# A change to a kernel

A Trainium2 kernel in raw Bass. Each change is traced through the code before it is run; then its result is given, and at the end why.

## The inputs

From the reference program:

~~~python
D_MODEL = 1024
BATCH = 1
SEQ = 512
DEPTH = 2
CHUNK = 64
D_PLE = 256
N_GROUPS = 4
GROUP_W = D_MODEL // N_GROUPS
HEAD_DIM = 64
N_HEADS_GROUP = GROUP_W // HEAD_DIM
D_FF = 2816
NORM_EPS = 1e-6
CONV_W = 4
LRU_C = 8.0
FOX_BLOCK = 128
RW_DECAY_RANK = 64
RW_A_RANK = 64
RW_GATE_RANK = 128
RW_IN_W = 3 * GROUP_W + RW_DECAY_RANK + RW_A_RANK + RW_GATE_RANK
RW_OFFSETS = (GROUP_W, 2 * GROUP_W, 3 * GROUP_W, 3 * GROUP_W + RW_DECAY_RANK,
              3 * GROUP_W + RW_DECAY_RANK + RW_A_RANK)
RW_GN_EPS = 64e-5
SW_WINDOW = 128
SW_WINDOW_CHUNKS = SW_WINDOW // CHUNK
SW_KV_HEADS = 2
KV_W = SW_KV_HEADS * HEAD_DIM
IN_WIDTHS = (GROUP_W, GROUP_W,
             GROUP_W, GROUP_W, GROUP_W, N_HEADS_GROUP,
             GROUP_W, GROUP_W, GROUP_W,
             RW_DECAY_RANK, RW_A_RANK, RW_GATE_RANK,
             GROUP_W, KV_W, KV_W)
D_IN = sum(IN_WIDTHS)
IN_OFFSETS = tuple(int(o) for o in np.cumsum(IN_WIDTHS)[:-1])
~~~

The reference program's inputs, by name, type and shape:

~~~text
x: float32 [1, 512, 1024]
p: float32 [2, 1, 512, 256]
ffn1_pre: float32 [2, 1024]
ffn1_post: float32 [2, 1024]
ffn1_wg: float32 [2, 1024, 2816]
ffn1_wu: float32 [2, 1024, 2816]
ffn1_wd: float32 [2, 2816, 1024]
mix_pre: float32 [2, 1024]
mix_post: float32 [2, 1024]
w_in: float32 [2, 1024, 2820]
lru_conv_w: float32 [2, 4, 256]
lru_conv_b: float32 [2, 256]
lru_wa: float32 [2, 4, 64, 64]
lru_ba: float32 [2, 256]
lru_wx: float32 [2, 4, 64, 64]
lru_bx: float32 [2, 256]
lru_lambda: float32 [2, 256]
fox_fb: float32 [2, 4]
rw_mu: float32 [2, 1024]
rw_w0: float32 [2, 256]
rw_w2: float32 [2, 64, 256]
rw_a0: float32 [2, 256]
rw_a2: float32 [2, 64, 256]
rw_g2: float32 [2, 128, 256]
rw_kk: float32 [2, 256]
rw_ka: float32 [2, 256]
rw_rk: float32 [2, 4, 64]
rw_ln_g: float32 [2, 256]
rw_ln_b: float32 [2, 256]
sw_sinks: float32 [2, 4]
grp_gain: float32 [2, 1024]
w_out: float32 [2, 1024, 1024]
ffn2_pre: float32 [2, 1024]
ffn2_post: float32 [2, 1024]
ffn2_wg: float32 [2, 1024, 2816]
ffn2_wu: float32 [2, 1024, 2816]
ffn2_wd: float32 [2, 2816, 1024]
pe_pre: float32 [2, 1024]
pe_wg: float32 [2, 1024, 1024]
pe_wp: float32 [2, 256, 1024]
pe_post: float32 [2, 1024]
~~~

## The kernel

This version passes the check below. Parts that the changes do not touch are left out, as marked.

~~~python
from contextlib import ExitStack
import numpy as np
import concourse.bass as bass
from concourse import mybir
F32 = mybir.dt.float32
F32R = mybir.dt.float32r
ALU = mybir.AluOpType
ACT = mybir.ActivationFunctionType
AX = mybir.AxisListType
P = 128
SEQ = 512
TB = SEQ // P
D = 1024
KD = D // P
DFF = 2816
KF = DFF // P
DEPTH = 2
GW = 256
NH = 4
HD = 64
DPLE = 256
UNIT = 2048
UP_STEPS = KF // 2
DOWN = KF // 2
FFN_UNITS = 2 * UP_STEPS + DOWN
# ... lines 26 to 37 left out
CH = 64
NCH = SEQ // CH
# ... lines 40 to 53 left out
CST = {}
_at = 0
for _n, _w in (("ident", 128), ("ones", 128), ("bones", 128), ("causal", 128), ("band", 256), ("tri", 128),
# ... lines 57 to 59 left out
NCST = _at
NCST_F32 = CST["mask4"]
# ... lines 62 to 67 left out
LAYER_SEMS = ["small_in", "raw0", "raw1", "hi_done", "lo_done", "unit_done", "sq_ready", "stat_mm", "ysq_rdy", "ysq_sum", "stat_post", "norm_sd",
        "norm_r", "norm_rstd", "rstd_used", "h_f", "h_hi_rdy", "h_rdy", "x_upd", "x_pool", "y_scaled", "sq_pair", "silu_done",
        "act_f", "act_hi_rdy", "act_rdy", "down_d", "y_evac", "dve_step", "act_step", "tile_evac",
        "wf_rdy", "f_mm", "f_t", "f_tr", "f_y", "f_ln", "f_lf", "c_mm", "c_rdy", "cb_mm", "cb_rdy",
        "lam_e", "lam_sp", "lru_xc", "lru_mm", "lru_gt", "lru_a", "lru_t", "lru_s", "lru_poly", "lru_th",
        "lru_y", "at_s", "at_sc", "at_max", "at_es", "at_exp", "at_p", "at_tr", "at_pt", "at_pv",
        "at_y", "z_mixed", "rw_tanh", "rw_lora", "rw_gates", "rw_cum", "rw_E", "rw_kkr", "rw_sqk", "rw_ss",
        "rw_nrm", "rw_ops", "rw_bonus", "rw_tr", "rw_tok", "rw_bon", "rw_A", "rw_am", "rw_xl", "rw_P",
        "rw_Pe", "rw_TP", "rw_updw", "rw_updt", "rw_av", "rw_avE", "rw_m1", "rw_m1E", "rw_vp", "rw_vpE", "rw_u",
        "rw_usb", "rw_x", "rw_s", "rw_y", "rw_yE", "rw_mean", "rw_ym", "rw_ysq", "rw_var", "rw_sd", "rw_kn", "rw_knb", "rw_gs", "rw_gsb",
        "rw_done", "p_in", "p_hi", "p_rdy", "pt_mm", "gate_rdy", "grp_sq", "grp_sum", "grp_mm", "grp_sd", "grp_r",
        "grp_rstd"]
ATT_UNITS = 2 * NH * TB
ATT_TICKS = 3 + ATT_UNITS + 4
R_PREP = 4
DENSE = ["R"] * 7
# ... lines 84 to 90 stand in the diff
class Buffers:
    pass
class Semaphores:
    pass
def make_semaphores(make):
    s = Semaphores()
    s.in_cst, s.in_masks, s.out_dma = make("in_cst"), make("in_masks"), make("out_dma")
    s.in_x = [make(f"in_x{n}") for n in range(KD // 2)]
    s.of_layer = [make(name) for name in LAYER_SEMS]
    (s.small_in, s.raw0, s.raw1, s.hi_done, s.lo_done, s.unit_done, s.sq_ready,
     s.stat_mm, s.ysq_rdy, s.ysq_sum, s.stat_post, s.norm_sd, s.norm_r, s.norm_rstd, s.rstd_used, s.h_f,
     s.h_hi_rdy, s.h_rdy, s.x_upd, s.x_pool, s.y_scaled, s.sq_pair, s.silu_done, s.act_f, s.act_hi_rdy, s.act_rdy,
     s.down_d, s.y_evac, s.dve_step, s.act_step, s.tile_evac, s.wf_rdy, s.f_mm, s.f_t, s.f_tr,
     s.f_y, s.f_ln, s.f_lf, s.c_mm, s.c_rdy, s.cb_mm,
     s.cb_rdy, s.lam_e, s.lam_sp, s.lru_xc, s.lru_mm, s.lru_gt, s.lru_a,
     s.lru_t, s.lru_s, s.lru_poly, s.lru_th, s.lru_y, s.at_s,
# ... lines 107 to 111 left out
     s.rw_vpE, s.rw_u, s.rw_usb, s.rw_x, s.rw_s, s.rw_y, s.rw_yE, s.rw_mean,
# ... lines 113 to 115 left out
     s.grp_rstd) = s.of_layer
    return s
def host_constants():
    c = np.zeros((P, NCST), np.float32)
    i = np.arange(P)
    c[:, CST["ident"]:CST["ident"] + P] = np.eye(P)
    c[:, CST["ones"]:CST["ones"] + P] = 1
    same = (i[:, None] // CH) == (i[None, :] // CH)
# ... lines 124 to 134 left out
    first = (i[:, None] // CH) * CH + CH
    c[:, CST["band"]:CST["band"] + 2 * P] = np.where((w[None] >= first) & (w[None] < first + P), 0, NEG)
    c[:, CST["tri"]:CST["tri"] + P] = i[:, None] <= i[None, :]
    c[:, CST["reset"]:CST["reset"] + SEQ] = (np.arange(SEQ) % CH != 0)[None]
    c[:, CST["cols"]:CST["cols"] + 4] = np.array([EPS, GN_EPS, 1.0, 0.0], np.float32)[None]
    return c
def build(nc, x_in, p_in, units, small, consts, out):
    ctx = ExitStack()
    with ctx:
        def sb(name, shape, dt=F32):
            return ctx.enter_context(nc.sbuf_tensor(name, shape, dt))
        x = sb("x", [P, KD, SEQ])
        raw = sb("raw", [P, 2, UNIT])
        whi = sb("whi", [P, 2, UNIT], F32R)
        wlo = sb("wlo", [P, 2, UNIT], F32R)
        scr = sb("scr", [P, 4, SEQ])
        sm = sb("sm", [P, NSMALL])
        cst = sb("cst", [P, NCST_F32])
        masks = sb("masks", [P, NCST - NCST_F32], mybir.dt.bfloat16)
        sd = sb("sd", [P, 4 * TB])
# ... lines 155 to 161 stand in the diff
            return nc.alloc_sbuf_tensor_at(name, [P] + shape, dt, offset=base + 4 * tile_offset)
        HALF, TOP = 16 * SEQ, 38 * SEQ + 16
        h_hi, h_lo = at("h_hi", 0, [KD, SEQ], F32R), at("h_lo", 8 * SEQ, [KD, SEQ], F32R)
        y_ffn = at("y_ffn", 0, [KD, SEQ])
        act_hi = at("act_hi_t", HALF, [KF, SEQ], F32R)
        act_lo = at("act_lo_t", HALF + KF * SEQ, [KF, SEQ], F32R)
        y_mix, gate = at("y_mix", HALF, [KD, SEQ]), at("gate", HALF + 8 * SEQ, [KD, SEQ])
        ysq = [at("ysq_ffn", HALF, [KD, SEQ]), at("ysq", HALF + 16 * SEQ, [KD, SEQ])]
        p_raw = at("p_raw", 8 * SEQ, [2, SEQ])
        p_hi, p_lo = at("p_hi", 10 * SEQ, [2, SEQ], F32R), at("p_lo", 12 * SEQ, [2, SEQ], F32R)
        o = HALF
        z = at("z", o, [8, SEQ + 1]); o += 8 * (SEQ + 1)
        lg = at("lg", o, [2, SEQ]); o += 1024
        fq = at("fq", o, [2, SEQ]); o += 1024
        fk = at("fk", o, [2, SEQ]); o += 1024
        fv = at("fv", o, [TB, GW]); o += 1024
        sq = at("sq", o, [2, SEQ]); o += 1024
        sk = at("sk", o, [SEQ]); o += 512
        sv = at("sv", o, [TB, 2 * HD]); o += 512
        lx = at("lx", o, [2, SEQ + 3]); o += 2 * (SEQ + 3)
        assert o <= TOP
        def rt(name, tile, shape=None):
            return at(name, TOP + tile * SEQ, shape or [SEQ])
        kr = rt("kr", 0, [2, SEQ])
        e1, e3, e2, bg, kg, nrm, bon, gg = (rt(n, 2 + i) for i, n in enumerate(
            ("e1", "e3", "e2", "bg", "kg", "nrm", "bon", "gg")))
        tok = rt("tok", 10, [4, TB, P])
        st = rt("st", 0, [NCH, HD])
        m1, av, us, yr, vp = rt("m1", 3), rt("av", 4, [8, HD]), rt("us", 5, [8, HD]), rt("yr", 6), rt("vp", 7, [8, HD])
        gsd, ym = rt("gsd", 4), rt("ym", 7)
        am = at("am", 0, [8, 4, P])
        tm, wm, xl, pm = (at(n, 4096 + 1024 * i, [8, P]) for i, n in enumerate(("tm", "wm", "xl", "pm")))
        xc, gr, gi, la, lth = (rt(n, 14 + i) for i, n in enumerate(("xc", "gr", "gi", "la", "lth")))
        cb, prob, probT = rt("cb", 14, [2, SEQ]), rt("prob", 16, [3, SEQ]), rt("probT", 19, [2, SEQ])
        gsq = rt("gsq", 14, [6, SEQ])
        psum = ctx.enter_context(nc.psum_tensor("psum", [P, 8, SEQ], F32))
        s = make_semaphores(lambda name: ctx.enter_context(nc.semaphore(name)))
        b = Buffers()
        b.s, b.x, b.raw, b.whi, b.wlo, b.scr = s, x, raw, whi, wlo, scr
        b.psum, b.sm, b.cst, b.masks, b.sd = psum, sm, cst, masks, sd
        b.rinv, b.wf_hi, b.wf_lo, b.tiny, b.h_hi, b.h_lo = rinv, wf_hi, wf_lo, tiny, h_hi, h_lo
        b.y_ffn, b.act_hi, b.act_lo, b.y_mix, b.gate, b.p_raw = y_ffn, act_hi, act_lo, y_mix, gate, p_raw
        b.p_hi, b.p_lo, b.z, b.lx, b.lg, b.fq = p_hi, p_lo, z, lx, lg, fq
        b.fk, b.fv, b.sq, b.sk, b.sv, b.kr = fk, fv, sq, sk, sv, kr
        b.e1, b.e3, b.e2, b.bg, b.kg, b.nrm = e1, e3, e2, bg, kg, nrm
        b.bon, b.gg, b.tok, b.st, b.m1, b.av = bon, gg, tok, st, m1, av
        b.us, b.yr, b.vp, b.gsd, b.ym, b.am = us, yr, vp, gsd, ym, am
# ... lines 209 to 218 stand in the diff
    s, scr = b.s, b.scr
# ... lines 220 to 230 stand in the diff
            nc.vector.tensor_copy(b.masks[:, :], scr[:, :, :].rearrange("p a n -> p (a n)")[:, 0:NCST - NCST_F32])
def store_output(nc, out, b):
    s = b.s
    with nc.Block() as block:
        @block.sync
        def _(sp):
            for n in range(KD // 2):
                sp.dma_start(out[:, 2 * n:2 * n + 2, :], b.x[:, 2 * n:2 * n + 2, :]).then_inc(s.out_dma, 16)
            sp.wait_ge(s.out_dma, 16 * (KD // 2))
def run_layer(nc, layer, p_in, units, small, b):
    s, x, raw, whi, wlo, scr, psum = b.s, b.x, b.raw, b.whi, b.wlo, b.scr, b.psum
    h_hi, h_lo, y_ffn, y_mix, gate, act_hi, act_lo = b.h_hi, b.h_lo, b.y_ffn, b.y_mix, b.gate, b.act_hi, b.act_lo
    z, lx, lg, fq, fk, fv, sq, sk, sv = b.z, b.lx, b.lg, b.fq, b.fk, b.fv, b.sq, b.sk, b.sv
    sm, cst, sd, rinv, tiny = b.sm, b.cst, b.sd, b.rinv, b.tiny
    V, A, T = nc.vector, nc.scalar, nc.tensor
    def vec(name, j=0, w=1):
        return sm[:, VEC[name] + j:VEC[name] + j + w]
    def mat(name, a, w):
        return sm[:, SM[name] + a:SM[name] + a + w]
    def con(name, a=0, w=P):
        if CST[name] >= NCST_F32:
            return b.masks[:, CST[name] - NCST_F32 + a:CST[name] - NCST_F32 + a + w]
        return cst[:, CST[name] + a:CST[name] + a + w]
    ident, ones, bones = con("ident"), con("ones"), con("bones")
    eps, gn_eps, one = con("cols", 0, 1), con("cols", 1, 1), con("cols", 2, 1)
    YG = [lambda j: lx[:, j, 3:3 + SEQ], lambda j: fq[:, j, :], lambda j: z[:, 4 + j, 1:1 + SEQ], lambda j: fk[:, j, :]]
    SPLIT_ORDER = [0, 1, 2, 3, 6, 7, 4, 5]
# ... lines 258 to 264 stand in the diff
    rinv_a = tiny[:, 128:160]
    knorm, gnorm = tiny[:, 160:168], tiny[:, 168:176]
    def ubase(stage):
        return {0: U_FFN1, 1: U_FFN2}[stage]
    def sp_program(sp):
        sp.dma_start(sm[:, :], small[bass.ds(layer, 1)].rearrange("a p n -> (a p) n")).then_inc(s.small_in, 16)
        lu = units[bass.ds(layer, 1)].rearrange("a u p n -> (a u) p n")
        for j in range(2):
            sp.dma_start(raw[:, j, :], lu[j]).then_inc(s.raw0 if j == 0 else s.raw1, 16)
        with sp.Fori(0, NUNITS // 2 - 1) as i:
            for j in range(2):
                src = units[bass.ds(layer, 1), bass.ds(2 * i + (2 + j), 1)].rearrange("a u p n -> (a u p) n")
                sp.wait_ge(s.lo_done, 2 * i + (j + 1))
                sp.dma_start(raw[:, j, :], src).then_inc(s.raw0 if j == 0 else s.raw1, 16)
    def pool_program(pool):
        def lo(j, u):
# ... lines 281 to 291 left out
        def help_norm(n, y):
            q = PRE[n]
            def add_pair(i):
                pool.wait_ge(s.sq_ready, KD * q + 2 * i + 2)
                a = 2 * (i % 2)
                nc.gpsimd.tensor_tensor(scr[:, a, :], scr[:, a, :], scr[:, a + 1, :], ALU.add).then_inc(s.sq_pair, 1)
# ... lines 298 to 312 left out
    def spread(bank, column):
        for t in range(TB):
            last = T.matmul(psum[:, bank, t * P:(t + 1) * P], column(t), ident, start=True, stop=True)
        return last
    def spread_heads(bank, values):
        for hh in range(2):
            for t in range(TB):
                last = T.matmul(psum[hh * HD:(hh + 1) * HD, bank, t * P:(t + 1) * P],
                                values[:, 2 * t + hh:2 * t + hh + 1].broadcast_to([P, HD]), ident, start=True, stop=True)
        return last
    def head_sums(bank, src):
        for t in range(TB):
            last = T.matmul(psum[:, bank, 2 * t:2 * t + 2], src[:, t * P:(t + 1) * P], bones[:, 0:P:HD],
                            start=True, stop=True)
        return last
    def pe_attention(pe):
        pe.wait_ge(s.f_t, 1)
        for t in range(TB):
            last = T.transpose(psum[:, 2, t * NH:(t + 1) * NH], b.probT[0:NH, 0, t * P:(t + 1) * P], ident[0:NH, 0:NH])
        last.then_inc(s.f_tr, 1)
# ... lines 333 to 341 stand in the diff
        for h in range(NH):
            spread(h, lambda t: ctok[:, t * NH + h:t * NH + h + 1].broadcast_to([P, P])).then_inc(s.cb_mm, 1)
        yield
        def scores(n):
            kind, h, i = n // 16, (n // 4) % 4, n % 4
            if n >= 2:
                pe.wait_ge(s.at_sc, n - 1)
            else:
                pe.wait_ge(s.cb_rdy, n + 1)
            q = slice(i * P, (i + 1) * P)
            if kind == 0:
                r = slice(HD * (h % 2), HD * (h % 2) + HD)
                w = (i + 1) * P
                T.matmul(psum[:, n % 2, 0:w], fq[r, h // 2, q], fk[r, h // 2, 0:w], start=True, stop=False)
                last = T.matmul(psum[:, n % 2, w - P:w], ident, con("causal"), start=False, stop=True)
            else:
                r = slice(HD * (h // 2), HD * (h // 2) + HD)
# ... lines 359 to 362 left out
        def key_blocks(n):
            kind, i = n // 16, n % 4
            return list(range(0, i + 1)) if kind == 0 else list(range(max(i - 1, 0), i + 1))
# ... lines 366 to 374 left out
        def weigh(n):
# ... lines 376 to 382 left out
            rows = slice(HD * (h % 2), HD * (h % 2) + HD)
            blocks = key_blocks(n)
            for j, kb in enumerate(blocks):
                v = fv[:, kb, h * HD:(h + 1) * HD] if kind == 0 else sv[:, kb, (h // 2) * HD:(h // 2) * HD + HD]
# ... lines 387 to 398 left out
    def pe_rwkv(pe):
        for p in range(2):
# ... lines 401 to 411 left out
            head_sums(7, scr[:, 0, :]).then_inc(s.rw_ss, 1)
# ... lines 413 to 416 left out
            T.matmul(psum[:, 6, :], bones, scr[:, 1, :], start=True, stop=True).then_inc(s.rw_bonus, 1)
# ... lines 418 to 420 left out
            for q, src in ((0, b.kr[:, 0, :]), (1, b.bg[:, :]), (3, z[:, 6 + p, 1:1 + SEQ]), (2, b.kg[:, :])):
                if q == 2:
                    pe.wait_ge(s.rw_bon, p + 1)
                for t in range(TB):
# ... lines 425 to 431 left out
            for q in range(8):
                hh, t = q % 2, q // 2
                r = slice(HD * hh, HD * hh + HD)
                if q >= 4:
                    pe.wait_ge(s.rw_am, 8 * p + q - 3)
                kk_r = b.kr[r, :, t * P:(t + 1) * P]
# ... lines 438 to 470 left out
            for q in range(8):
                hh, t = q % 2, q // 2
                last = T.matmul(psum[:, 4, q * HD:(q + 1) * HD], b.am[:, q, 2, :], b.tok[:, 3, t, hh * HD:(hh + 1) * HD],
                                start=True, stop=True)
            last.then_inc(s.rw_av, 1)
            for q in range(8):
                hh, t = q % 2, q // 2
                last = T.matmul(psum[hh * HD:(hh + 1) * HD, 5, t * P:(t + 1) * P],
                                b.tok[:, 0, t, hh * HD:(hh + 1) * HD], b.wm[:, q, :], start=True, stop=True)
            last.then_inc(s.rw_m1, 1)
            yield
            pe.wait_ge(s.rw_avE, p + 1)
            for q in range(8):
                last = T.matmul(psum[:, 6, q * HD:(q + 1) * HD], b.wm[:, q, :], b.av[:, q, :], start=True, stop=True)
            last.then_inc(s.rw_vp, 1)
# ... lines 486 to 491 stand in the diff
                for hh in range(2):
                    hr = slice(hh * HD, (hh + 1) * HD)
                    last = T.matmul(psum[r, 4 + 2 * hh, 0:HD], b.m1[hr, cc * CH:(cc + 1) * CH], b.st[hr, cc, :],
                                    start=True, stop=True)
                last.then_inc(s.rw_u, 1)
                yield
                if cc < NCH - 1:
                    pe.wait_ge(s.rw_usb, 8 * p + cc + 1)
                    for hh in range(2):
                        hr = slice(hh * HD, (hh + 1) * HD)
# ... lines 502 to 520 stand in the diff
            yield
            pe.wait_ge(s.rw_ysq, p + 1)
            head_sums(5, scr[:, 0, :]).then_inc(s.rw_var, 1)
            pe.wait_ge(s.rw_gs, p + 1)
            spread_heads(4, gnorm).then_inc(s.rw_gsb, 1)
            yield
    def group_sum(bank, col, i):
        for t in range(TB):
            last = T.matmul(psum[:, bank, col + t:col + t + 1], b.gsq[:, i % 6, t * P:(t + 1) * P], ones[:, 0:1],
                            start=(i in (0, 6) and t == 0), stop=(i in (4, 7) and t == TB - 1), skip_group_check=True)
        if i in (4, 7):
            last.then_inc(s.grp_mm, 1)
    def last_rstd(pe):
        pe.wait_ge(s.grp_r, 2)
        spread(6, lambda t: rinv[:, 12 + t:13 + t].broadcast_to([P, P])).then_inc(s.grp_rstd, 1)
    def pe_groups(pe):
# ... lines 537 to 547 left out
    def pe_program(pe):
        def blk(slot, n):
            return whi[:, slot, n * P:(n + 1) * P], wlo[:, slot, n * P:(n + 1) * P]
        def mm3(dst, w, a_hi, a_lo, start, stop):
            T.matmul(dst, w[0], a_hi, start=start, stop=False)
            T.matmul(dst, w[0], a_lo, start=False, stop=False)
            return T.matmul(dst, w[1], a_hi, start=False, stop=stop)
        def mm3t(dst, a_hi, a_lo, w_hi, w_lo, start, stop):
            T.matmul(dst, a_hi, w_hi, start=start, stop=False)
            T.matmul(dst, a_hi, w_lo, start=False, stop=False)
            return T.matmul(dst, a_lo, w_hi, start=False, stop=stop)
        def stat(n, i, bank):
# ... lines 560 to 565 left out
            for t in range(TB):
                last = T.matmul(psum[:, bank, t:t + 1], scr[:, (0, 2, 0, 2, 3)[i], t * P:(t + 1) * P], ones[:, 0:1],
                                start=(i == 0 and t == 0), stop=(i == SUMS - 1 and t == TB - 1),
                                skip_group_check=True)
            last.then_inc(s.stat_mm, 1)
        def stat_post(n, bank):
# ... lines 572 to 574 left out
            for i, k in enumerate((0, KD - 2, KD - 1)):
# ... lines 576 to 579 left out
                for t in range(TB):
                    last = T.matmul(psum[:, bank, t:t + 1], sqs[:, k, t * P:(t + 1) * P], ones[:, 0:1],
                                    start=(i == 0 and t == 0), stop=(i == 2 and t == TB - 1), skip_group_check=True)
# ... lines 583 to 603 left out
        def ffn(f):
# ... lines 605 to 613 left out
                last.then_inc(s.unit_done, 1)
            def up_unit():
                for k in range(KD):
                    for j in range(2):
                        last = mm3(psum[:, 2 + j, :], blk((u0 + 1) % 2, 2 * k + j), h_hi[:, k, :], h_lo[:, k, :],
                                   k == 0, k == KD - 1)
                last.then_inc(s.unit_done, 1)
            pe.wait_ge(s.lo_done, u0 + 1)
            gate_unit(True)
            pe.wait_ge(s.lo_done, u0 + 2)
            up_unit()
            with pe.Fori(0, UP_STEPS - 1) as i:
                pe.wait_ge(s.lo_done, 2 * i + (u0 + 3))
                pe.wait_ge(s.silu_done, i + (UP_STEPS * f + 2))
                gate_unit(False)
                pe.wait_ge(s.lo_done, 2 * i + (u0 + 4))
# ... lines 630 to 640 stand in the diff
            def act_tile(t, m, ff):
                if isinstance(m, int):
                    return t[:, 2 * m + ff, :]
                return t[:, bass.ds(2 * m + ff, 1), :].rearrange("p a n -> p (a n)")
            pe.wait_ge(s.lo_done, d0 + 1)
            pe.wait_ge(s.act_rdy, UP_STEPS * f + 2)
            down(d0 % 2, 0, True)
            with pe.Fori(0, 4) as i:
                for j in (1, 2):
                    pe.wait_ge(s.lo_done, 2 * i + (d0 + j + 1))
                    pe.wait_ge(s.act_rdy, 2 * i + (UP_STEPS * f + j + 2))
                    down((d0 + j) % 2, 2 * i + j, False)
            pe.wait_ge(s.lo_done, d0 + 10)
            pe.wait_ge(s.act_rdy, UP_STEPS * f + 11)
            down((d0 + 9) % 2, 9, False)
            pe.wait_ge(s.lo_done, d0 + 11)
            pe.wait_ge(s.act_rdy, UP_STEPS * (f + 1) + 1)
            slot = (d0 + 10) % 2
            for d in range(KD):
                for ff in range(2):
                    last = mm3(psum[:, d, :], blk(slot, ff * KD + d), act_hi[:, 20 + ff, :], act_lo[:, 20 + ff, :],
                               False, ff == 1)
                last.then_inc(s.down_d, 1)
                if d == KD - 1:
                    pe.wait_ge(s.down_d, KD * (f + 1))
                    pe.sem_inc(s.unit_done, 1)
            pe.wait_ge(s.y_evac, Y_BASE[n_post] + 1)
            stat_post(n_post, 0)
            pe.wait_ge(s.y_evac, Y_BASE[n_post] + 2)
# ... lines 670 to 675 stand in the diff
        rwkv = pe_rwkv(pe)
        for m, name in enumerate(MIX_UNITS):
            u = U_MIX + m
            bank = 2 * (m % 2)
            unit_ready(u)
            if m >= 2:
                pe.wait_ge(s.tile_evac, 2 * (m - 1))
            if name == "fv":
                for t in range(TB):
                    for k in range(KD):
                        c = slice(t * P, (t + 1) * P)
                        last = mm3t(psum[:, bank + t // 2, (t % 2) * GW:(t % 2 + 1) * GW], h_hi[:, k, c], h_lo[:, k, c],
                                    whi[:, u % 2, k * GW:(k + 1) * GW], wlo[:, u % 2, k * GW:(k + 1) * GW],
                                    k == 0, k == KD - 1)
            elif name == "skv":
                for k in range(KD):
                    mm3(psum[:, bank, :], blk(u % 2, 2 * k), h_hi[:, k, :], h_lo[:, k, :], k == 0, k == KD - 1)
                for t in range(TB):
                    for k in range(KD):
                        c = slice(t * P, (t + 1) * P)
# ... lines 696 to 714 left out
        for k in range(KD):
            last = mm3(psum[0:NH, 7, :], (b.wf_hi[:, k * NH:(k + 1) * NH], b.wf_lo[:, k * NH:(k + 1) * NH]),
# ... lines 717 to 719 left out
        turns = {"R": rwkv, "T": pe_attention(pe), "G": pe_groups(pe)}
        for turn in MERGE:
# ... lines 722 to 760 left out
    def act_attention(act, link):
# ... lines 762 to 777 left out
        act.wait_ge(s.f_y, 1)
        link(A.activation(f_e, f_y, ACT.Abs))
        link(A.activation(f_e, f_e, ACT.Exp, scale=-1.0))
        A.activation(f_e, f_e, ACT.Ln, bias=one).then_inc(s.f_ln, 1)
        yield
        yield
        for h in range(NH):
# ... lines 785 to 793 left out
    def act_rwkv(act):
        for p in range(2):
            act.wait_ge(s.rw_kkr, p + 1)
            A.activation(scr[:, 0, :], b.kr[:, 0, :], ACT.Square).then_inc(s.rw_sqk, 1)
# ... lines 798 to 812 left out
            for n, q in enumerate((0, 1, 3, 2)):
                act.wait_ge(s.rw_tr, 4 * p + n + 1)
                A.activation(b.tok[:, q, :, :].rearrange("p t n -> p (t n)"), psum[:, 4 + q, :], ACT.Copy
# ... lines 816 to 833 left out
            for cc in range(2 * NCH - 1):
                yield
            act.wait_ge(s.rw_y, p + 1)
# ... lines 837 to 839 left out
            A.activation(scr[:, 0, :], b.ym[:, :], ACT.Square).then_inc(s.rw_ysq, 1)
            yield
            act.wait_ge(s.rw_var, p + 1)
            A.activation(gnorm, psum[:, 5, 0:8], ACT.Sqrt, bias=gn_eps, scale=1.0 / HD).then_inc(s.rw_sd, 1)
            yield
    def act_groups(act):
# ... lines 846 to 854 left out
        act.wait_ge(s.rw_y, 2)
# ... lines 856 to 861 left out
    def act_program(act):
        steps = [0]
        def link(ins):
            steps[0] += 1
            ins.then_inc(s.act_step, 1)
            act.wait_ge(s.act_step, steps[0])
# ... lines 868 to 872 left out
        def hi_u(u):
            if u < NUNITS:
                hi(u % 2, 16 * (u // 2 + 1), u - 1 if u >= 2 else None)
        def square(n, k, src):
# ... lines 877 to 881 left out
            A.activation(scr[:, k % 4, :], src, ACT.Square).then_inc(s.sq_ready, 1)
        def square_post(n, k, src):
            A.activation(b.ysq[0 if n in (N_FFN1P, N_FFN2P) else 1][:, k, :], src, ACT.Square).then_inc(s.ysq_rdy, 1)
        def root(n, bank, width):
# ... lines 886 to 891 left out
            A.activation(sd[:, 0:TB], psum[:, bank, 0:TB], ACT.Sqrt, bias=eps, scale=1.0 / width).then_inc(s.norm_sd, 1)
        def h_part(n_apply, k):
            act.wait_ge(s.h_f, n_apply + 1)
            A.activation(h_hi[:, k, :], scr[:, n_apply % 4, :], ACT.Copy).then_inc(s.h_hi_rdy, 1)
# ... lines 896 to 900 left out
        def norm_of_x(n, upd, apply0):
# ... lines 902 to 908 left out
            if n == N_FFN1:
                hi_u(0)
            for k in range(KD):
                h_part(apply0 + k, k)
            if n == N_FFN1:
                hi_u(1)
        def ffn(f):
            u0 = ubase(f)
            n_post = (N_FFN1P, N_FFN2P)[f]
            with act.Fori(0, UP_STEPS) as i:
                act.wait_ge(s.unit_done, 2 * i + (u0 + 1))
                act.wait_ge(s.act_f, i + (UP_STEPS * f + 1))
                A.activation(scr[:, 0:2, :], psum[:, 0:2, :], ACT.Silu).then_inc(s.silu_done, 1)
                hi(u0 % 2, 16 * i + 16 * ((u0 + 2) // 2 + 1), None)
                act.wait_ge(s.act_f, i + (UP_STEPS * f + 2))
                A.activation(act_hi[:, bass.ds(2 * i, 2), :], scr[:, 2:4, :], ACT.Copy).then_inc(s.act_hi_rdy, 1)
                act.wait_ge(s.unit_done, 2 * i + (u0 + 2))
                hi((u0 + 1) % 2, 16 * i + 16 * ((u0 + 3) // 2 + 1), None)
            d0 = u0 + 2 * UP_STEPS
# ... lines 928 to 942 left out
            hi_u(d0 + DOWN + 1)
            root(n_post, 0, D)
        act.sem_inc(s.silu_done, 1)
        def lru_gates(j):
            for g, (dst, bias) in enumerate(((b.gr, "ba"), (b.gi, "bx"))):
# ... lines 948 to 950 left out
                A.activation(dst[:, :], psum[:, 4 + g, :], ACT.Sigmoid, bias=vec(bias, j)).then_inc(s.lru_gt, 1)
# ... lines 952 to 956 left out
            A.activation(b.gr[:, :], b.la[:, :], ACT.Square).then_inc(s.lru_a, 1)
        def lru_roots(j):
            act.wait_ge(s.lru_t, j + 1)
            A.activation(b.gr[:, :], b.gr[:, :], ACT.Sqrt).then_inc(s.lru_s, 1)
            act.wait_ge(s.lru_poly, j + 1)
            A.activation(b.lth[:, :], b.lth[:, :], ACT.Tanh, scale=float(np.sqrt(2 / np.pi))).then_inc(s.lru_th, 1)
        norm_of_x(N_FFN1, 0, 0)
        act.wait_ge(s.small_in, 16)
        A.activation(b.wf_hi[:, :], mat("wf", 0, 32), ACT.Copy).then_inc(s.wf_rdy, 1)
        link(A.activation(lam_t[0], vec("lam", 0, 2), ACT.Abs))
        A.activation(lam_t[1], lam_t[0], ACT.Exp, scale=-1.0).then_inc(s.lam_e, 1)
        ffn(0)
        norm_of_x(N_MIX, 1, 8)
        rwkv = act_rwkv(act)
        for m, name in enumerate(MIX_UNITS):
# ... lines 972 to 977 stand in the diff
            if name in ("wag", "k", "r", "v"):
                A.activation(z[:, 2 * m:2 * m + 2, 1:1 + SEQ], two, ACT.Copy).then_inc(s.tile_evac, 2)
            elif name == "lx":
                A.activation(lx[:, :, 3:3 + SEQ], two, ACT.Copy).then_inc(s.tile_evac, 2)
            elif name == "fq":
                A.activation(fq[:, :, :], two, ACT.Copy, scale=HD ** -0.5).then_inc(s.tile_evac, 2)
            elif name == "sq":
                A.activation(sq[:, :, :], two, ACT.Copy, scale=HD ** -0.5).then_inc(s.tile_evac, 2)
            elif name == "skv":
                A.activation(sk[:, :], psum[:, bank, :], ACT.Copy).then_inc(s.tile_evac, 1)
                A.activation(sv[:, :, :].rearrange("p t n -> p (t n)"), psum[:, bank + 1, :], ACT.Copy
                             ).then_inc(s.tile_evac, 1)
            else:
# ... lines 991 to 997 stand in the diff
                A.activation(z[:, 1, 1:1 + SEQ], z[:, 1, 1:1 + SEQ], ACT.Sigmoid).then_inc(s.rw_tanh, 1)
            if m == 4 or m == 5 or m == 7 or m == 8:
                next(rwkv)
            if m == 6 or m == 9:
                lru_gates(0 if m == 6 else 1)
        turns = {"R": rwkv, "T": act_attention(act, link), "G": act_groups(act)}
        for turn in MERGE:
            next(turns[turn])
        act.wait_ge(s.rw_done, 2)
        for j in range(2):
            A.activation(b.gsq[:, j, :], YG[2](j), ACT.Square).then_inc(s.grp_sq, 1)
        act.wait_ge(s.grp_mm, 2)
        A.activation(sd[:, 12:16], psum[:, 3, 12:16], ACT.Sqrt, bias=eps, scale=1.0 / GW).then_inc(s.grp_sd, 1)
        for j in range(2):
# ... lines 1012 to 1024 stand in the diff
        for d in range(KD):
            act.wait_ge(s.pt_mm, d + 1)
            A.activation(y_mix[:, d, :], psum[:, 2 + d % 4, :], ACT.Copy).then_inc(s.y_evac, 1)
            wait_x(3, d)
            square(N_PE, d, x[:, d, :])
        root(N_PE, 7, D)
        for k in range(KD):
            h_part(32 + k, k)
# ... lines 1033 to 1038 stand in the diff
                for k in range(KD):
# ... lines 1040 to 1046 stand in the diff
        dve.wait_ge(s.f_tr, 1)
        V.tensor_tensor(f_y, psum[:, 2, 0:16], vec("fb", 0, 16), ALU.add).then_inc(s.f_y, 1)
        yield
        dve.wait_ge(s.f_ln, 1)
        V.scalar_tensor_tensor(f_l, f_y, 0.0, f_e, ALU.min, ALU.subtract).then_inc(s.f_lf, 1)
        dve.wait_ge(s.c_mm, 1)
        V.tensor_copy(ctok, psum[:, 3, 0:16]).then_inc(s.c_rdy, 1)
        dve.wait_ge(s.c_rdy, 1)
        yield
        yield
        def top(n):
            kind, h, i = n // 16, (n // 4) % 4, n % 4
            w = (i + 1) * P if kind == 0 else min(i + 1, 2) * P
            dst = b.prob[:, n % 3, 0:w]
            dve.wait_ge(s.at_s, n + 1)
            if n >= 3:
# ... lines 1063 to 1065 left out
            if kind == 0:
                V.scalar_tensor_tensor(dst, psum[:, n % 2, 0:w], ctok[:, i * NH + h:i * NH + h + 1], key_sum[h][:, 0:w],
                                       ALU.add, ALU.add).then_inc(s.at_sc, 1)
            else:
                V.tensor_tensor(dst, psum[:, n % 2, 0:w], con("band", 2 * P - w, w), ALU.add).then_inc(s.at_sc, 1)
            dve.wait_ge(s.at_sc, n + 1)
            i = V.tensor_reduce(nmax[:, n % 4:n % 4 + 1], dst, AX.X, ALU.max, negate=True)
# ... lines 1073 to 1095 left out
    def dve_rwkv(dve, link):
        for p in range(2):
            k_, r_, v_ = (z[:, 2 * m + p, 1:1 + SEQ] for m in (1, 2, 3))
            V.tensor_scalar(b.kr[:, 0, :], k_, vec("kk", p), None, ALU.mult).then_inc(s.rw_kkr, 1)
# ... lines 1100 to 1102 left out
            link(V.tensor_tensor_scan(b.e1[:, :], con("reset", 0, SEQ), b.e3[:, :], 0.0, ALU.mult, ALU.add))
# ... lines 1104 to 1107 left out
            link(V.scalar_tensor_tensor(scr[:, 1, :], r_, vec("rk", p), b.kg[:, :], ALU.mult, ALU.mult))
# ... lines 1109 to 1114 left out
            link(V.tensor_tensor(b.kr[:, 0, :], b.kr[:, 0, :], psum[:, 7, :], ALU.mult))
            link(V.tensor_tensor(b.bg[:, :], b.kr[:, 0, :], b.bg[:, :], ALU.mult))
# ... lines 1117 to 1119 left out
            link(V.scalar_tensor_tensor(b.kr[:, 0, :], b.kr[:, 0, :], -1.0, b.e3[:, :], ALU.mult, ALU.mult))
            V.tensor_tensor(b.kr[:, 1, :], r_, b.e1[:, :], ALU.mult).then_inc(s.rw_ops, 1)
# ... lines 1122 to 1127 left out
            for q in range(8):
                dve.wait_ge(s.rw_A, 8 * p + q + 1)
                V.tensor_tensor(b.am[:, q, :, :].rearrange("p g n -> p (g n)"), psum[:, 4 + q % 4, :],
                                con("mask4", 0, 4 * P), ALU.mult).then_inc(s.rw_am, 1)
            dve.wait_ge(s.rw_am, 8 * (p + 1))
            def level(l):
                V.tensor_tensor(b.xl[:, :, :], b.am[:, :, 0, :],
                                con("level", l * P)[:, None, :].broadcast_to([P, 8, P]), ALU.mult).then_inc(s.rw_xl, 1)
# ... lines 1136 to 1138 left out
            halves = [slice(4 * half, 4 * half + 4) for half in range(2)]
# ... lines 1140 to 1164 left out
            V.memset(b.st[:, 0, :], 0.0).then_inc(s.rw_s, 1)
            yield
            dve.wait_ge(s.rw_vpE, p + 1)
            for cc in range(NCH):
                r, t = slice(64 * (cc % 2), 64 * (cc % 2) + 64), cc // 2
                dve.wait_ge(s.rw_u, 8 * p + cc + 1)
                V.tensor_tensor(b.us[r, 2 * t:2 * t + 2, :], psum[r, 4:8:2, 0:HD], b.vp[r, 2 * t:2 * t + 2, :], ALU.add
                                ).then_inc(s.rw_usb, 1)
                yield
                if cc < NCH - 1:
                    dve.wait_ge(s.rw_x, 7 * p + cc + 1)
                    dve.wait_ge(s.rw_s, 8 * p + cc + 1)
                    link(V.tensor_tensor(b.st[:, cc + 1, :], psum[:, 5, 0:HD], b.st[:, cc, :], ALU.add))
                    last = (cc + 1) * CH - 1
                    V.tensor_scalar(b.st[:, cc + 1, :], b.st[:, cc + 1, :], b.e1[:, last:last + 1], None, ALU.mult
# ... lines 1180 to 1183 left out
            V.scalar_tensor_tensor(b.ym[:, :], psum[:, 4, :], -1.0 / HD, b.yr[:, :], ALU.mult, ALU.add
# ... lines 1185 to 1215 left out
    def dve_program(dve):
        steps = [0]
        def link(ins):
            steps[0] += 1
            ins.then_inc(s.dve_step, 1)
            dve.wait_ge(s.dve_step, steps[0])
        def invert(n):
# ... lines 1223 to 1225 left out
            V.reciprocal(rinv[:, 0:TB], sd[:, 0:TB]).then_inc(s.norm_r, 1)
# ... lines 1227 to 1235 left out
        def apply(n, tiles, bank, apply0, gain):
            dve.wait_ge(s.norm_rstd, n + 1)
            cnt = len(tiles)
            for k in range(cnt + 1):
                if k < cnt:
                    src, g, _ = tiles[k]
                    i = V.scalar_tensor_tensor(scr[:, (apply0 + k) % 4, :], src, g, psum[:, bank, :], ALU.mult, ALU.mult)
# ... lines 1243 to 1246 left out
                if k >= 1:
                    dst = tiles[k - 1][2]
                    dve.wait_ge(s.h_hi_rdy, apply0 + k)
                    V.tensor_tensor(h_lo[:, dst, :], scr[:, (apply0 + k - 1) % 4, :], h_hi[:, dst, :], ALU.subtract
# ... lines 1251 to 1267 left out
        def ffn(f):
            with dve.Fori(0, UP_STEPS) as i:
                dve.wait_ge(s.silu_done, i + (UP_STEPS * f + 2))
                dve.wait_ge(s.unit_done, 2 * i + (ubase(f) + 2))
                dve.wait_ge(s.act_rdy, i + (UP_STEPS * f + 1))
                V.tensor_tensor(scr[:, 2:4, :], scr[:, 0:2, :], psum[:, 2:4, :], ALU.mult).then_inc(s.act_f, 1)
                dve.wait_ge(s.act_hi_rdy, i + (UP_STEPS * f + 1))
                V.tensor_tensor(act_lo[:, bass.ds(2 * i, 2), :], scr[:, 2:4, :], act_hi[:, bass.ds(2 * i, 2), :],
                                ALU.subtract).then_inc(s.act_rdy, 1)
        dve.sem_inc(s.act_f, 1)
# ... lines 1278 to 1307 left out
        dve.wait_ge(s.small_in, 16)
        apply_x(N_FFN1, 0, "ffn1_pre")
        dve.wait_ge(s.wf_rdy, 1)
        V.tensor_tensor(b.wf_lo[:, :], mat("wf", 0, 32), b.wf_hi[:, :], ALU.subtract).then_inc(s.wf_rdy, 1)
        dve.wait_ge(s.lam_e, 1)
        e, w, w2, acc = lam_t[1], lam_t[2], lam_t[3], lam_t[4]
        link(V.tensor_scalar(w, e, 2.0, None, ALU.add))
        link(V.reciprocal(w2, w))
        link(V.tensor_tensor(w, w2, e, ALU.mult))
        link(V.tensor_tensor(w2, w, w, ALU.mult))
        link(V.memset(acc, 1.0 / 19))
        for n in range(17, 0, -2):
            link(V.tensor_tensor(acc, acc, w2, ALU.mult))
            link(V.tensor_scalar(acc, acc, 1.0 / n, None, ALU.add))
        link(V.tensor_tensor(acc, acc, w, ALU.mult))
        link(V.tensor_scalar(w, vec("lam", 0, 2), -1.0, 0.0, ALU.mult, ALU.max))
# ... lines 1324 to 1329 stand in the diff
        add_squares(N_FFN1P)
        invert(N_FFN1P)
        residual(N_FFN1P, y_ffn, 1, True, 1)
        invert(N_MIX)
        apply_x(N_MIX, 8, "mix_pre")
        dve.wait_ge(s.down_d, KD)
        link(V.memset(z[:, :, 0:1], 0.0))
        link(V.memset(lx[:, :, 0:3], 0.0))
        for m in range(4):
            dve.wait_ge(s.tile_evac, 2 * (m + 1))
            link(V.tensor_tensor(scr[:, 2:4, :], z[:, 2 * m:2 * m + 2, 0:SEQ], z[:, 2 * m:2 * m + 2, 1:1 + SEQ],
                                 ALU.subtract))
            for j in range(2):
                V.scalar_tensor_tensor(z[:, 2 * m + j, 1:1 + SEQ], scr[:, 2 + j, :], vec("mu", 2 * m + j),
                                       z[:, 2 * m + j, 1:1 + SEQ], ALU.mult, ALU.add).then_inc(s.z_mixed, 1)
            dve.wait_ge(s.z_mixed, 2 * (m + 1))
# ... lines 1346 to 1358 left out
        V.tensor_copy(b.probT[0:NH, 0, :], psum[0:NH, 7, :]).then_inc(s.f_t, 1)
        turns = {"R": rwkv, "T": dve_attention(dve, link), "G": dve_groups(dve)}
        for turn in MERGE:
# ... lines 1362 to 1398 left out
    with nc.Block() as block:
        @block.sync
        def _(sp):
            sp_program(sp)
# ... lines 1403 to 1414 left out
def kernel(**inputs):
# ... lines 1416 to 1422 left out
    def ffn_units(wg, wu, wd):
        for i in range(UP_STEPS):
# ... lines 1425 to 1432 left out
    for l in range(DEPTH):
        w_in = a["w_in"][l]
        todo = list(ffn_units(a["ffn1_wg"][l], a["ffn1_wu"][l], a["ffn1_wd"][l]))
        for name in MIX_UNITS:
            if name == "sq":
                w = w_in[:, 2308:2564].reshape(D, NH, HD)[:, [0, 2, 1, 3]].reshape(D, GW)
# ... lines 1439 to 1442 left out
        todo += list(ffn_units(a["ffn2_wg"][l], a["ffn2_wu"][l], a["ffn2_wd"][l]))
# ... lines 1444 to 1464 left out
        for h in range(NH):
            r, c = HD * (h % 2), P * (h // 2) + HD * (h % 2)
            small[l, r:r + HD, SM["bda"] + c:SM["bda"] + c + HD] = a["lru_wa"][l, h]
            small[l, r:r + HD, SM["bdx"] + c:SM["bdx"] + c + HD] = a["lru_wx"][l, h]
# ... lines 1469 to 1471 left out
        small[l, :, SM["wf"]:SM["wf"] + 32] = cols(w_in, 1280, NH)
# ... lines 1473 to 1485 left out
~~~

## The check

Each version is built for the chip and then run in the instruction-level simulator with its race detector on. The run must end, and the outputs must be finite and agree with the reference within bounds. A version can fail by a data race, a semaphore race, a deadlock, NaN or inf, wrong values, a read of memory that it has not written, or a refusal by the build. The simulator fills memory that was never written with NaN and refuses most reads of bytes that still belong to an earlier tile. The race detector takes semaphore waits and drains, with what follows from them, as order. Queue order serves between TensorE's matmuls and transposes, except in the row-tile case below; on another engine it does not order a compute instruction's write after an earlier compute instruction's read, whatever the distance. It also counts as data races, when nothing orders them, two engines on one PSUM bank and 32-partition quadrant, reads included; two matmuls from different row tiles of one tiling mode into one bank and quadrant; and two Pool instructions in which different Q7 cores both read or both write the same 16 partitions, the cores being counted from each operand's start partition. A wait on an engine's compute instruction covers its earlier compute instructions. Most reads of SBUF or PSUM bytes last written under another tensor's name are refused, padding included.

## Change 1, to the kernel above

~~~diff
--- before.py
+++ after.py
@@ -84,7 +84,7 @@
 CHAIN = ["R", "T"] * (2 + 2 * NCH - 1)
 TAIL = ["R", "T"] * 3
 PREP = ["R", "T", "T"] * R_PREP
-MERGE = ["R", "T", "R", "T", "R", "T"] + DENSE[3:] + CHAIN + TAIL + PREP + DENSE
+MERGE = ["T", "R", "T", "R", "T"] + DENSE[2:] + CHAIN + TAIL + PREP + DENSE
 _left = ATT_TICKS - MERGE.count("T")
 MERGE += ["R", "T"] * _left + ["G"] + ["R"] * 2 + ["G"] + ["R"] * 2 + ["G"]
 MERGE += ["R"] * (2 * (R_PREP + 7 + 2 + 2 * NCH - 1 + 3) - R_PREP - MERGE.count("R") - 2) + ["G", "R", "R"]
@@ -155,7 +155,7 @@
         rinv = sb("rinv", [P, 4 * TB])
         wf_hi = sb("wf_hi", [P, KD * NH], F32R)
         wf_lo = sb("wf_lo", [P, KD * NH], F32R)
-        tiny = sb("tiny", [P, 176])
+        tiny = sb("tiny", [P, 208])
         base = nc.sbuf_base
         sb("arena", [P, 60 * SEQ])
         def at(name, tile_offset, shape, dt=F32):
@@ -209,10 +209,11 @@
         b.tm, b.wm, b.xl, b.pm, b.xc, b.gr = tm, wm, xl, pm, xc, gr
         b.gi, b.la, b.lth, b.cb, b.prob, b.probT, b.gsq, b.ysq = gi, la, lth, cb, prob, probT, gsq, ysq
         load_input(nc, x_in, consts, b)
+        layer_range = range(s.of_layer[0].num, s.of_layer[-1].num + 1)
+        assert [sem.num for sem in s.of_layer] == list(layer_range)
         with nc.Fori(0, DEPTH) as layer:
             run_layer(nc, layer, p_in, units, small, b)
-            for sem in s.of_layer:
-                nc.sync.sem_clear(sem)
+            nc.sync.sem_clear(layer_range)
             nc.all_engine_barrier()
         store_output(nc, out, b)
 def load_input(nc, x_in, consts, b):
@@ -220,11 +221,12 @@
     with nc.Block() as block:
         @block.sync
         def _(sp):
-            sp.dma_start(scr[:, :, :].rearrange("p a n -> p (a n)")[:, 0:NCST - NCST_F32], consts[:, NCST_F32:NCST]
-                         ).then_inc(s.in_masks, 16)
-            sp.dma_start(b.cst[:, :], consts[:, 0:NCST_F32]).then_inc(s.in_cst, 16)
             for n in range(KD // 2):
                 sp.dma_start(b.x[:, 2 * n:2 * n + 2, :], x_in[:, 2 * n:2 * n + 2, :]).then_inc(s.in_x[n], 16)
+                if n == 0:
+                    sp.dma_start(scr[:, :, :].rearrange("p a n -> p (a n)")[:, 0:NCST - NCST_F32],
+                                 consts[:, NCST_F32:NCST]).then_inc(s.in_masks, 16)
+                    sp.dma_start(b.cst[:, :], consts[:, 0:NCST_F32]).then_inc(s.in_cst, 16)
         @block.vector
         def _(dve):
             dve.wait_ge(s.in_masks, 16)
@@ -258,7 +260,9 @@
     key_sum = [b.cb[:, 0, :], b.cb[:, 1, :], scr[:, 2, :], scr[:, 3, :]]
     la8n, la8p = tiny[:, 0:2], tiny[:, 2:4]
     lam_t = [tiny[:, 4 + 2 * i:6 + 2 * i] for i in range(6)]
-    f_y, f_e, f_l, ctok = (tiny[:, 16 + 16 * i:32 + 16 * i] for i in range(4))
+    f_y, f_e, ctok = (tiny[:, 16 + 16 * i:32 + 16 * i] for i in range(3))
+    f_pad = tiny[:, 176:204]
+    f_l = f_pad[:, 12:28]
     nsink, nmax, esink = tiny[:, 80:84], tiny[:, 84:88], tiny[:, 88:92]
     kam1 = tiny[:, 92:94]
     rsum = tiny[:, 96:128]
@@ -333,9 +337,8 @@
         yield
         pe.wait_ge(s.f_lf, 1)
         for t in range(TB):
-            for t2 in range(t + 1):
-                last = T.matmul(psum[:, 3, t * NH:(t + 1) * NH], con("tri") if t2 == t else ones,
-                                f_l[:, t2 * NH:(t2 + 1) * NH], start=(t2 == 0), stop=(t2 == t))
+            last = T.matmul(psum[:, 3, 0:TB * NH], con("tri") if t == 0 else ones,
+                            f_pad[:, (TB - 1 - t) * NH:(2 * TB - 1 - t) * NH], start=(t == 0), stop=(t == TB - 1))
         last.then_inc(s.c_mm, 1)
         yield
         pe.wait_ge(s.c_rdy, 1)
@@ -486,6 +489,17 @@
             yield
             pe.wait_ge(s.rw_m1E, p + 1)
             pe.wait_ge(s.rw_vpE, p + 1)
+            def outputs(t):
+                for hh in range(2):
+                    hr = slice(hh * HD, (hh + 1) * HD)
+                    q = 2 * t + hh
+                    for cc in (2 * t, 2 * t + 1):
+                        r = slice(cc % 2 * CH, (cc % 2 + 1) * CH)
+                        dst = psum[hr, 7, cc * CH:(cc + 1) * CH]
+                        T.matmul(dst, b.us[:, q, :], b.am[:, q, 1, r], start=True, stop=False)
+                        T.matmul(dst, b.tok[:, 3, t, hr], b.am[:, q, 3, r], start=False, stop=False)
+                        last = T.matmul(dst, b.st[hr, cc, :], b.kr[hr, 1, cc * CH:(cc + 1) * CH], start=False, stop=True)
+                return last
             for cc in range(NCH):
                 r, t = slice(64 * (cc % 2), 64 * (cc % 2) + 64), cc // 2
                 pe.wait_ge(s.rw_s, 8 * p + cc + 1)
@@ -502,19 +516,11 @@
                         T.matmul(psum[hr, 5, 0:HD], b.tok[r, 1, t, hr], b.us[r, 2 * t + hh, :], start=True, stop=False)
                         last = T.matmul(psum[hr, 5, 0:HD], b.tok[r, 2, t, hr], b.tok[r, 3, t, hr], start=False, stop=True)
                     last.then_inc(s.rw_x, 1)
+                    if cc % 2:
+                        outputs(cc // 2)
                     yield
             pe.wait_ge(s.rw_usb, 8 * (p + 1))
-            for hh in range(2):
-                hr = slice(hh * HD, (hh + 1) * HD)
-                for t in range(TB):
-                    q = 2 * t + hh
-                    for cc in (2 * t, 2 * t + 1):
-                        r = slice(cc % 2 * CH, (cc % 2 + 1) * CH)
-                        dst = psum[hr, 7, cc * CH:(cc + 1) * CH]
-                        T.matmul(dst, b.us[:, q, :], b.am[:, q, 1, r], start=True, stop=False)
-                        T.matmul(dst, b.tok[:, 3, t, hr], b.am[:, q, 3, r], start=False, stop=False)
-                        last = T.matmul(dst, b.st[hr, cc, :], b.kr[hr, 1, cc * CH:(cc + 1) * CH], start=False, stop=True)
-            last.then_inc(s.rw_y, 1)
+            outputs(TB - 1).then_inc(s.rw_y, 1)
             yield
             pe.wait_ge(s.rw_yE, p + 1)
             T.matmul(psum[:, 4, :], bones, b.yr[:, :], start=True, stop=True).then_inc(s.rw_mean, 1)
@@ -630,11 +636,12 @@
                 pe.wait_ge(s.act_f, i + (UP_STEPS * f + 2))
                 up_unit()
             d0 = u0 + 2 * UP_STEPS
-            pe.wait_ge(s.silu_done, UP_STEPS * (f + 1) + 1)
-            pe.wait_ge(s.act_f, UP_STEPS * (f + 1) + 1)
             def down(slot, m, start):
                 for ff in range(2):
-                    for d in range(KD):
+                    for d in (4, 5, 6, 7, 0, 1, 2, 3):
+                        if start and ff == 0 and d == 0:
+                            pe.wait_ge(s.silu_done, UP_STEPS * (f + 1) + 1)
+                            pe.wait_ge(s.act_f, UP_STEPS * (f + 1) + 1)
                         last = mm3(psum[:, d, :], blk(slot, ff * KD + d), act_tile(act_hi, m, ff), act_tile(act_lo, m, ff),
                                    start and ff == 0, False)
                 last.then_inc(s.unit_done, 1)
@@ -670,6 +677,7 @@
             rstd(n_post, 1)
         def unit_ready(u):
             pe.wait_ge(s.lo_done, u + 1)
+        pe.wait_ge(s.in_cst, 16)
         norm(N_FFN1)
         ffn(0)
         norm(N_MIX)
@@ -972,6 +980,7 @@
             u = U_MIX + m
             if m == 7 or m == 10:
                 lru_roots(0 if m == 7 else 1)
+            hi_u(u + 2)
             act.wait_ge(s.unit_done, u + 1)
             bank = 2 * (m % 2)
             two = psum[:, bank:bank + 2, :]
@@ -991,7 +1000,6 @@
                 dst = {"lg": lg, "fk": fk}.get(name)
                 dst = dst[:, :, :] if dst is not None else fv[:, :, :].rearrange("p (a t) n -> p a (t n)", a=2)
                 A.activation(dst, two, ACT.Copy).then_inc(s.tile_evac, 2)
-            hi_u(u + 2)
             if m == 2:
                 act.wait_ge(s.z_mixed, 2)
                 A.activation(z[0:64, 0, 1:1 + SEQ], z[0:64, 0, 1:1 + SEQ], ACT.Tanh).then_inc(s.rw_tanh, 1)
@@ -1012,13 +1020,13 @@
             group_hi(act, 6 + j, 4 + j)
         for m in range(4):
             u = U_OUT + m
+            hi_u(u + 2)
             act.wait_ge(s.unit_done, u + 1)
             for j in range(2):
                 d = 2 * m + j
                 bank = 2 * (m % 2) + j
                 square_post(N_MIXP, d, psum[:, bank, :])
                 A.activation(y_mix[:, d, :], psum[:, bank, :], ACT.Copy, scale=vec("mix_post", d)).then_inc(s.y_evac, 1)
-            hi_u(u + 2)
         root(N_MIXP, 7, D)
         norm_of_x(N_FFN2, 2, 24)
         ffn(1)
@@ -1033,6 +1041,7 @@
         hi_u(U_WP + 2)
         for m in range(4):
             u = U_WG + m
+            hi_u(u + 2)
             act.wait_ge(s.unit_done, u + 1)
             if m == 0:
                 act.wait_ge(s.y_evac, Y_BASE[N_PEP] + KD)
@@ -1040,7 +1049,6 @@
                     square_post(N_PEP, k, y_mix[:, k, :])
             for j in range(2):
                 A.activation(gate[:, 2 * m + j, :], psum[:, 2 * (m % 2) + j, :], ACT.Sigmoid).then_inc(s.gate_rdy, 1)
-            hi_u(u + 2)
             if m == 1:
                 root(N_PEP, 7, D)
     def dve_attention(dve, link):
@@ -1324,6 +1332,7 @@
         link(V.scalar_tensor_tensor(acc, acc, 2.0, w, ALU.mult, ALU.add))
         link(V.tensor_scalar(la8n, acc, -8.0, None, ALU.mult))
         V.tensor_scalar(la8p, acc, 8.0, None, ALU.mult).then_inc(s.lam_sp, 1)
+        link(V.memset(f_pad[:, 0:12], 0.0))
         link(V.tensor_scalar(nsink, vec("sink", 0, 4), -1.0, None, ALU.mult))
         link(V.tensor_scalar(kam1, vec("ka", 0, 2), -1.0, 1.0, ALU.mult, ALU.add))
         ffn(0)
~~~

### Trace

1. The hunks in order.
 - MERGE: the opening becomes T R T R T plus `DENSE[2:]`.
 - `tiny` grows from 176 to 208 columns.
 - The clears of the layer semaphores become one `sem_clear(layer_range)` behind an assert.
 - `load_input`: the masks and cst DMAs move behind x chunk 0.
 - `f_l` moves to `f_pad[:, 12:28]`, and `ctok` to tiny 48:64.
 - Cumulative sum in bank 3: ten narrow matmuls become four of 16 columns.
 - RWKV: `outputs(t)` writes bank 7 inside the chunk loop.
 - FFN `down`: bank order is 4-7 then 0-3, and two waits move to d == 0.
 - PE gains `pe.wait_ge(s.in_cst, 16)`.
 - ACT: `hi_u(u + 2)` moves ahead of the evacuation in three loops.
 - DVE gains a memset of `f_pad[:, 0:12]`.

2. MERGE counts. The old opening holds 3 R + 4 R = 7 R and 3 T. The new one holds 2 R + 5 R = 7 R and 3 T. `_left` and the closing R count are unchanged, so no generator is run past its end. PE, ACT and DVE walk the same list. DVE T1 increments `f_lf` before waiting on `c_mm`; PE T1 waits on `f_lf` and then gives `c_mm`. PE T1 sits behind PE R4, whose partners sit ahead of T1 on DVE and ACT too. No cycle.

3. MERGE and PSUM. T0 on PE now runs before R4 and writes bank 2 after `pe.wait_ge(s.f_t, 1)`. Could ACT still be reading bank 2 for mix unit m = 9 (bank 2*(9%2) = 2)? PE's own wait at m = 10 is `tile_evac` 18, which covers m = 8 only. `f_t` comes from the DVE copy just before the turns. ACT runs `lru_roots(1)` at m == 10, after the evacuation of m = 9, and its `lru_th` 2 gates the last use of `lth` (tile 18). `prob` covers tiles 16-18, so that use has to precede the attention turns. A DVE wait on `lru_th` ahead of `f_t` would close the question, but DVE lines 1346 to 1358 and PE lines 696 to 714 and 717 to 719 are left out. Nothing printed shows an unordered pair.
 Bank 3 at T1 waits on `f_lf`, after `f_ln`, which ACT gives after all its evacuations. Banks 0-3 at T2 come later still. Those close.

4. MERGE and SBUF. T2, where ACT fills `key_sum` (cb and scr 2, 3), now precedes R6. Could R6 use scr 2 or 3? The same R code runs for p = 1 in PREP and DENSE, while T turns keep reading `key_sum`, so R code cannot use those tiles. The printed R code uses scr 0 and 1. cb lies over xc and gr, whose printed users precede the turns. Closed as far as printed.

5. Space and columns. `tiny` grows by 128 bytes per partition. NSMALL is left out, so no total can be formed. f_y is 16:32, f_e 32:48, ctok 48:64, nsink begins at 80, rsum to gnorm occupy 96:176, and f_pad is 176:204, inside 208. No overlap.

6. Clears. The assert requires `num` to run consecutively. Semaphores are made in `LAYER_SEMS` order with nothing between them, and `in_cst`, `in_masks`, `in_x` and `out_dma` are made earlier, outside the range. The clear keeps its place between the end of the layer's Block and `all_engine_barrier()`. Whether the builder takes a range on this queue is not printed.

7. Load. The masks DMA fills scr, and DVE waits `in_masks` 16 before copying. The Block end precedes ACT's first squares into scr. cst now lands later. PE waits `in_cst` 16 before its first matmul, and ACT's `eps` is read in `root`, on statistics that PE made after that wait. `in_cst` is not a layer semaphore, so it is still 16 in layer 1. Each DMA has its own semaphore, so none shares a count. Closed.

8. Cumulative sum. Slices for t = 0..3 start at f_pad columns 12, 8, 4, 0, each 16 wide.
 - t = 0: `tri` on f_l 0:16, so each block b gets its own prefix.
 - t = 1: block b reads f_pad 8+4b, which is f_l block b-1; block 0 reads pad 8:12.
 - t = 3: block 3 reads f_pad 12:16 = f_l block 0; blocks 0-2 read pad 0:12.
 Block b receives tri·f_l[b] plus ones·f_l[0..b-1], as before. Start on t = 0 covers all 16 columns and stop is on t = 3, one group in the bank. If the pad were unwritten, this would be a read of memory that the kernel has not written, which the check can fail. `link(V.memset(f_pad[:, 0:12], 0.0))` precedes `f_lf` on DVE, and PE waits `f_lf`. The next layer's memset follows the barrier.

9. `outputs(t)` operands. At cc = 1, PE has waited `rw_s` 8p+2 and `rw_usb` 8p+2. `us[:, 0:2, :]` needs rows 0-63 from cc = 0 and 64-127 from cc = 1; both are in. `st` 0 and 1 are in. At cc = 3 it is t = 1 with counts 8p+4, and at cc = 5 t = 2 with 8p+6. cc = 7 skips the branch, and `outputs(3)` follows `rw_usb` 8(p+1) and `rw_s` 8p+8. All four t are covered and `rw_y` is given once. No yield is added or dropped.

10. `outputs(t)` in PSUM. Does another chain step use bank 7? U goes to banks 4 and 6 (`4 + 2 * hh`), x to 5, and DVE reads `4:8:2` = 4 and 6, and 5. Earlier bank 7 readers, such as mask4 at q%4 = 3, precede `rw_m1E`, `rw_vpE` and `rw_usb`. Attention's unseen pv bank cannot sensibly be 7, since T turns also interleave with `head_sums(7, ...)` and the q%4 = 3 matmuls of p = 1.
 Start flags: the Trainium skill's PSUM page says a starting matmul clears written bits for the bank and the quadrants it writes. Each dst group of three finishes before the next opens in its quadrants, and hh 0 and 1 use different quadrants. The 64-row matmul of hh = 0 is always row tile 0 into partitions 0-63, and that of hh = 1 row tile 64 into 64-127, so no two row tiles of that mode share a quadrant. Moving t outside hh keeps this.
 For p = 1, bank 7 is rewritten only after PE's wait on `rw_yE` of p = 0.

11. `down`. With start true, banks 4-7 are written before `silu_done` and `act_f`. FFN gate and up use banks 0-3 only. Readers of 4-7 from earlier norms lie before `h_rdy`, and the wait on `act_rdy` UP_STEPS*f + 2 covers DVE. At d == 0 the waits UP_STEPS*(f+1)+1 hold banks 0-3: for f = 0 that is 12, the eleventh silu plus the initial increment. Each bank starts at ff == 0 once. Those increments need only the last gate and up units, issued earlier. In the Fori `start` is False, so nothing is emitted. Closed.

12. `hi_u(u + 2)` calls `hi(slot, raw count, u + 1)`, the same `unit_done` number as the wait behind it. The body of `hi` is left out; the call passes this number where the explicit-wait callers pass None. Can the earlier raw wait deadlock? Raw for unit u+2 needs `lo_done` u+1, which PE already had before computing unit u. No dependence on the delayed evacuation. The mix loop ends with U_MIX+12 = U_OUT+1 and the out loop goes on at U_OUT+2, so the order of splits is unchanged.

13. Memset neighbours. It is linked outside the Fori of `ffn`, and `dve_step` is cleared with the layer semaphores, so the step count stays consistent. `lam_sp` just before it touches other columns.

14. Weighing. No printed line yields a certain fault. The riskiest new access is the T0 write of bank 2 ahead of R4, closed through `f_t` and the DVE work before it, partly unseen. Next is the early write of bank 7, closed by `rw_usb` and by the chain's banks 4, 5 and 6. The range clear rests on the builder. The forecast is a pass.

Verdict before the run: it passes the check (chance of passing: 83 in 100).

### Result

The version passed the check.

## Why change 1 passed

A near version failed with a data race:

~~~text
RaceCondition: Single-core race (core 0)
READ(cst) without proper synchronization with prior op WRITE(cst) that updates in_cst to 16, but this READ only waited on in_cst >= 0. The prior op is SDMA packets on HWDGE queue of SP (qSPDynamicHW) engines 0,1,2,3,4,5,6,7,8,9,10,11,12,13,14,15 (#2 on engine 0).
Prior Instruction I-107 :  SP DMACopy out=[dt.float32@cst_set:[[900, 128], [1, 900]]] in=[dt.float32@consts_in_set:[[2692, 128], [1, 900]]] queue=qSPDynamicHW mode=Copy oob_is_err=True cce_op=AluOpType.bypass single_packet=False ant_dge_precooked=True  update:S[in_cst]+=16
[cut]
~~~

From that version to this one:

~~~diff
--- before.py
+++ after.py
@@ -156,5 +156,5 @@
         wf_hi = sb("wf_hi", [P, KD * NH], F32R)
         wf_lo = sb("wf_lo", [P, KD * NH], F32R)
-        tiny = sb("tiny", [P, 176])
+        tiny = sb("tiny", [P, 208])
         base = nc.sbuf_base
         sb("arena", [P, 60 * SEQ])
@@ -261,5 +261,7 @@
     la8n, la8p = tiny[:, 0:2], tiny[:, 2:4]
     lam_t = [tiny[:, 4 + 2 * i:6 + 2 * i] for i in range(6)]
-    f_y, f_e, f_l, ctok = (tiny[:, 16 + 16 * i:32 + 16 * i] for i in range(4))
+    f_y, f_e, ctok = (tiny[:, 16 + 16 * i:32 + 16 * i] for i in range(3))
+    f_pad = tiny[:, 176:204]
+    f_l = f_pad[:, 12:28]
     nsink, nmax, esink = tiny[:, 80:84], tiny[:, 84:88], tiny[:, 88:92]
     kam1 = tiny[:, 92:94]
@@ -335,8 +337,7 @@
         yield
         pe.wait_ge(s.f_lf, 1)
-        last = T.matmul(psum[:, 3, 0:TB * NH], con("tri"), f_l[:, 0:TB * NH], start=True, stop=False)
-        for t in range(1, TB):
-            last = T.matmul(psum[:, 3, t * NH:TB * NH], ones, f_l[:, 0:(TB - t) * NH], start=False, stop=(t == TB - 1),
-                            skip_group_check=True)
+        for t in range(TB):
+            last = T.matmul(psum[:, 3, 0:TB * NH], con("tri") if t == 0 else ones,
+                            f_pad[:, (TB - 1 - t) * NH:(2 * TB - 1 - t) * NH], start=(t == 0), stop=(t == TB - 1))
         last.then_inc(s.c_mm, 1)
         yield
@@ -677,4 +678,5 @@
         def unit_ready(u):
             pe.wait_ge(s.lo_done, u + 1)
+        pe.wait_ge(s.in_cst, 16)
         norm(N_FFN1)
         ffn(0)
@@ -1331,4 +1333,5 @@
         link(V.tensor_scalar(la8n, acc, -8.0, None, ALU.mult))
         V.tensor_scalar(la8p, acc, 8.0, None, ALU.mult).then_inc(s.lam_sp, 1)
+        link(V.memset(f_pad[:, 0:12], 0.0))
         link(V.tensor_scalar(nsink, vec("sink", 0, 4), -1.0, None, ALU.mult))
         link(V.tensor_scalar(kam1, vec("ka", 0, 2), -1.0, 1.0, ALU.mult, ALU.add))
~~~

The easiest thing to break was the load of `cst`. The change issues that DMA after x chunk 0, so the arrival of `in_x[0]` says nothing about `cst`. PE reads `ones` and `ident` out of `b.cst` in the first norm.

The line that keeps this right is `pe.wait_ge(s.in_cst, 16)` ahead of `norm(N_FFN1)`. It precedes every PE matmul and matches the one increment of 16.

The near version lacks that line. Its message names the write I-107, 900 columns into `cst`, and a READ that "only waited on in_cst >= 0". The reading instruction is cut off; it is likely a PE statistics matmul with `ones`.

The message supplies what decides: this read was without proper synchronization with the DMA's write of `cst`, and had waited on `in_cst` only for 0. The Trainium skill's DMA page agrees: completion is not FIFO per issuing engine, and only the full 16 means that all data landed.

In the kernel before the change the `cst` DMA stood ahead of the x DMAs, and no wait on `in_cst` is printed. What ordered the read there is not shown.

The early bank 7 writes hold through `rw_s` and `rw_usb`, and the chain's other printed writes go to banks 4, 5 and 6. The early `down` writes go to banks 4 to 7, with both waits kept before d == 0.

The trace in hindsight. One argument is false. Step 4 says that the R code for p = 1 runs while T turns keep reading `key_sum`. Only the 16 units of kind 0 read it, and 23 T turns (3 + 17 + 3) run before `PREP`; with `ATT_TICKS` at 3 + 32 + 4, those units are past by then. So that overlap does not show that R6 leaves scr 2 and 3 alone. The conclusions of the other printed steps stand. Step 7 decided it: PE waits for `in_cst` 16 before its first matmul, exactly what the near version lacked. Step 14 ranked the bank 2 write at T0 as riskiest instead. The recounts hold: 7 R and 3 T in both openings, `tile_evac` 18 for m = 0 to 8, and `silu_done` 12 for f = 0.

Steps 3 and 4 rested on left-out lines for bank 2 and for `key_sum`. Step 10 guessed the attention output bank. Step 7's ordering of ACT's `eps` read rests on the left-out start of `root`, and step 11's early readers of banks 4 to 7 are likewise unseen. The pass settles these doubts for the checker, and that the build takes `sem_clear(layer_range)`; it settles nothing about the chip.

To carry over. When a change moves a constant's load behind other DMAs of the same queue, check that the first engine to read the constant is still ordered after that load, for instance by a wait for that DMA's own semaphore at its full 16, since the arrival of a DMA issued ahead of it does not order it.
